# A change to a kernel

A Trainium2 kernel in raw Bass. Each change is traced through the code before it is run; then its result is given, and at the end why.

## The inputs

From the reference program:

~~~python
D_MODEL = 1024
BATCH = 1
SEQ = 256
DEPTH = 2
CTX_LEN = 256
GRID_W = 64
POOL_GROUPS = 4
POOL_WINDOWS = (2, 4, 8, 16)
POOL_GROUP_DIM = 64
POOL_WIDTH = POOL_GROUPS * POOL_GROUP_DIM
NA_HEADS = 4
NA_HEAD_DIM = 64
NA_WIDTH = NA_HEADS * NA_HEAD_DIM
NA_WIN_ROWS = 8
NA_WIN_COLS = 16
NA_QCOLS = 16
NA_KCOLS = NA_QCOLS + NA_WIN_COLS
SGU_GROUPS = 4
SGU_GROUP_DIM = 64
SGU_WIDTH = SGU_GROUPS * SGU_GROUP_DIM
SGU_CHUNK = 128
MLA_HEADS = 4
MLA_Q_RANK = 256
MLA_KV_RANK = 128
MLA_NOPE_DIM = 64
MLA_ROPE_DIM = 32
MLA_V_DIM = 64
MLA_WIDTH = MLA_HEADS * MLA_V_DIM
MLA_SCALE = (MLA_NOPE_DIM + MLA_ROPE_DIM) ** -0.5
ROPE_BASE = 10000.0
ATTN_Q_BLOCK = 128
MIX_WIDTH = POOL_WIDTH + NA_WIDTH + SGU_WIDTH + MLA_WIDTH
IN_A = POOL_WIDTH
IN_B = 3 * NA_WIDTH
IN_C = 2 * SGU_WIDTH
IN_D = MLA_Q_RANK + MLA_KV_RANK + MLA_ROPE_DIM
OFF_B = IN_A
OFF_C = OFF_B + IN_B
OFF_D = OFF_C + IN_C
IN_WIDTH = OFF_D + IN_D
N_EXPERTS = 16
N_EXPERT_GROUPS = 4
TOP_K = 2
D_EXPERT = 256
~~~

The reference program's inputs, by name, type and shape:

~~~text
x: float32 [1, 256, 1024]
c: float32 [1, 1024]
ctx: float32 [1, 256, 1024]
c_ctx: float32 [1024]
ada_w: float32 [2, 1024, 6144]
ada_b: float32 [2, 6144]
norm1_g: float32 [2, 1024]
norm2_g: float32 [2, 1024]
w_in: float32 [2, 1024, 1952]
w_out: float32 [2, 1024, 1024]
pool_w: float32 [2, 4, 64, 64]
pool_s: float32 [2, 256]
na_rpb: float32 [2, 4, 15, 31]
sgu_norm_g: float32 [2, 256]
sgu_w: float32 [2, 4, 128, 128]
sgu_b: float32 [2, 4, 128]
mla_q_norm_g: float32 [2, 256]
mla_w_uq: float32 [2, 256, 384]
mla_kv_norm_g: float32 [2, 128]
mla_w_ukv: float32 [2, 128, 512]
router_w: float32 [1024, 16]
router_b: float32 [16]
moe_w_gate: float32 [2, 16, 1024, 256]
moe_w_up: float32 [2, 16, 1024, 256]
moe_w_down: float32 [2, 16, 256, 1024]
final_g: float32 [1024]
~~~

## The kernel

This version passes the check below. Parts that the changes do not touch are left out, as marked.

~~~python
from contextlib import ExitStack
import numpy as np
import concourse.bass as bass
from concourse import mybir
F32 = mybir.dt.float32
F32R = mybir.dt.float32r
ALU = mybir.AluOpType
ACT = mybir.ActivationFunctionType
AX = mybir.AxisListType
P = 128
D = 1024
KC = D // P
S = 256
T = 2 * S
DEPTH = 2
# ... lines 16 to 32 left out
BW = 256
N_ADA, N_WIN, N_WOUT = 24, 8, 4
# ... lines 35 to 41 left out
C_ID, C_ONE, C_EPS, C_COS, C_SIN, C_FLIP, C_NEGM, C_INV, C_RANK = np.cumsum(
# ... lines 43 to 79 left out
        half, ch = g % 2, g // 2
# ... lines 81 to 86 left out
        for half in range(2):
# ... lines 88 to 93 left out
def build(nc, a, out):
    with ExitStack() as ctx:
# ... lines 96 to 175 left out
        N = Region(area_at, area_size)
# ... lines 177 to 180 left out
        nh = N.sb("nh", [P, 2, T])
        I = Region(area_at + 4096, area_size - 4096)
# ... lines 183 to 222 left out
        h_tok = [nc.alloc_sbuf_tensor_at(f"h_tok{i}", [P, 4, D], F32R, offset=h_at + 4 * KC * T * i) for i in range(2)]
# ... lines 224 to 241 left out
        ident = const[:, C_ID:C_ID + P]
        ones = const[:, C_ONE:C_ONE + P]
        eps = const[:, C_EPS:C_EPS + 1]
        bank = [ctx.enter_context(nc.psum_tensor(f"bank{i}", [P, 512], F32)) for i in range(8)]
# ... lines 246 to 256 left out
        ada_mm, m_row, m_turn, s_mod = sem("ada_mm"), sem("m_row"), sem("m_turn"), sem("s_mod")
# ... lines 258 to 276 left out
        s_const2, s_sel, s_pos, s_more, q_tok, q_ta, q_td = (sem(n) for n in (
            "s_const2", "s_sel", "s_pos", "s_more", "q_tok", "q_ta", "q_td"))
# ... lines 279 to 298 left out
        DENSE = E * rounds_before(DEPTH - 1)
        QUADS = N_ADA // 4
        def raw_of(l, r):
            n = raw_index(l, r)
            return ada_first[n - RAW] if RAW <= n < RAW + EARLY else raw[n % RAW]
        def landed(n):
            if RAW <= n < RAW + EARLY:
                return first_in[n - RAW], 16
            return loaded[n % RAW], 16 * (n // RAW + (n < RAW or n % RAW >= EARLY))
        def wide(block):
            return block[:, :, :].rearrange("p (k g) n -> p k (g n)", k=2)
        def quad(q):
            return [(q // QUADS, 4 * (q % QUADS) + g) for g in range(4)]
        W_COLS = [6, 7, 5, 4, 0, 1, 2, 3]
# ... lines 313 to 320 stand in the diff
        ORDER = []
        for l in range(DEPTH):
            w_in_blocks = [(l, N_ADA + b) for b in range(N_WIN)]
            w_out_blocks = [(l, N_ADA + N_WIN + b) for b in range(N_WOUT)]
            order = quad(0) + quad(1) if l == 0 else []
            for n in range(N_WIN):
                order = order + [w_in_blocks[n]]
                if l == 1 and n == 1:
# ... lines 329 to 335 stand in the diff
        def streams(l):
            return 2 if l < DEPTH - 1 else 1
        def split_index(l, r):
            return blocks_before(l) + l * SPLIT_PER_LAYER + r - N_ADA
        def raw_index(l, r):
            for n in range(DEPTH):
                before = blocks_before(n) + n * N_MOE + sum(len(o) for o in ORDER[:n])
                if (l, r) in ORDER[n]:
                    return before + ORDER[n].index((l, r))
            assert r == N_ADA + N_WIN + N_WOUT
            return blocks_before(l) + l * N_MOE + sum(len(o) for o in ORDER[:l + 1])
        def block_cols(r):
            return IN_W - 7 * BW + ROPE if r == N_ADA + 1 else BW
        def slot_of(r):
            return W_SLOT[r - N_ADA] if r < N_ADA + N_WIN else OUT_SLOT[r - N_ADA - N_WIN]
        def attention_jobs(l):
            jobs = [("na", pair, t) for pair in range(HEADS // 2) for t in (0, 1)]
            if streams(l) == 2:
                jobs += [("na", pair, t) for pair in range(HEADS // 2) for t in (2, 3)]
            jobs += [("mla", pair, t) for pair in range(HEADS // 2) for t in (0, 1)]
            if streams(l) == 2:
                jobs += [("mla", pair, t) for pair in range(HEADS // 2) for t in (2, 3)]
            return jobs
        SMALL = 11
        SUM_BANK = [6, 3, 7, 3, 7]
        def roots_before(i):
            return i + (3 if i > 2 else 0)
        def units_before(l):
            return sum(len(combine_units(n)) for n in range(l))
        X_BANK = [4, 5, 6, 7, 1, 2, 4, 5]
# ... lines 366 to 373 stand in the diff
        def strips(l, c):
            return [2 * s + c % 2 for s in range(2)] if streams(l) == 2 else [c % 4]
        JOBS = 16
        MIX_ORDER = [0, 1, 2, 3, 6, 4, 5, 7]
        MIX_BANK = {0: 0, 1: 1, 4: 7, 5: 2}
        MIX_PLACE = {0: 1, 1: 2, 4: 3, 5: 4}
        def mixed_by(l, c):
            kind, pair = ("na", c - 2) if c < 4 else ("mla", c - 6)
            return l * JOBS + max(i for i, job in enumerate(attention_jobs(l)) if job[0:2] == (kind, pair)) + 1
        def part_after(l, i):
            p = i - FIRST_PART[l]
            if 0 <= p < 2 * PARTS:
                return p
            return None
# ... lines 388 to 397 left out
                return q % RAW, q // RAW + 1
            q = 3 * j + (role if role < 2 else 5) - 1
            return q % RAW, i + (q // RAW + 1)
        def before(role, i, j):
            if isinstance(i, int) and 2 * i + j == 0:
                return 0
            return nth(role, i, j - 1)
        def round_start(l, k):
            m = rounds_before(l) + k
            r = N_ADA + N_WIN + N_WOUT
            s0 = split_index(l, r) + k * N_MOE
            n0 = raw_index(l, r) + k * N_MOE
            assert n0 % RAW == 0
# ... lines 411 to 416 stand in the diff
            return block[:, :, :].rearrange("p (r c) n -> p r c n", r=2)[:, :, c, :]
        def order(role, e):
            return nth(role, e // 2, e % 2)
        def rounds(eng, l, one_round, skip, finish=None, rest=None):
            first = []
            def read_first():
                eng.wait_ge(s_more, l + 1)
                first.append(eng.value_load(more[0:1, 0:1], min_val=0, max_val=1))
            def one_more(k):
                finish(k - 1)
                one_round(k)
                if k + 1 < ROUNDS[l]:
                    last_or_more(k + 1, eng.value_load(more[0:1, k:k + 1], min_val=0, max_val=1))
# ... lines 430 to 474 left out
        def _(sp):
# ... lines 476 to 483 left out
            def load_block(l, p):
# ... lines 485 to 491 left out
                if r < N_ADA + N_WIN:
                    src, c0 = w_in[bl], W_COLS[r - N_ADA] * BW
                    w = min(BW, IN_W - c0)
                else:
                    src, c0, w = w_out[bl], (r - N_ADA - N_WIN) * BW, BW
                sp.dma_start(raw_of(bl, r)[:, :, 0:w],
                             src[:, c0:c0 + w].rearrange("(k p) n -> p k n", p=P)).then_inc(loaded[n % RAW], 16)
# ... lines 499 to 527 left out
            for l in range(DEPTH):
                for p in range(RAW, len(ORDER[l])):
                    if p == ORDER[l].index((l, N_ADA + (4 if l else 3))):
# ... lines 531 to 535 left out
                def one_round(k, l=l):
# ... lines 537 to 561 left out
                    def store_tokens():
                        for half in range(2):
                            cs = slice(half * 512, (half + 1) * 512)
                            sp.wait_ge(q_ta, l * KC + 4 * (half + 1))
# ... lines 566 to 610 left out
        def _(pool):
# ... lines 612 to 651 left out
            for l in range(DEPTH):
# ... lines 653 to 682 left out
                if l == 0:
                    pool.wait_ge(s_bcast, 32)
                    pool.wait_ge(s_ident, 16)
                    for s in range(2):
                        ins = pool.tensor_tensor(strip_sum[:, s, :], ident[:, 64 * s:64 * s + E], ident[:, 64 * s + 32:64 * s + 32 + E], ALU.add)
                    then(ins)
                    pool.tensor_tensor(strip_sum[:, 2, :], strip_sum[:, 0, :], strip_sum[:, 1, :], ALU.add)
                pool.wait_ge(s_mod, QUADS * l + 5)
# ... lines 691 to 766 left out
        def _(act):
# ... lines 768 to 770 left out
            def split(l, r):
# ... lines 772 to 786 left out
                act.activation(w_hi[slot][:, :, 0:w], raw[n % RAW][:, :, 0:w], ACT.Copy).then_inc(split_hi, 1)
            def split_part(l, p):
# ... lines 789 to 797 left out
                ins = act.activation(w_hi[slot][:, ks, :], raw[n % RAW][:, ks, :], ACT.Copy)
                ins.then_inc(split_hi if ks.stop == KC else part_hi, 1)
            def norm(i, width, which, l):
                ns = width // S
                if i == 0:
# ... lines 803 to 805 left out
                    act.activation(fold_t[:, :, :].rearrange("p t n -> p (t n)"), bank[6][:, :], ACT.Copy).then_inc(n_fold, 1)
# ... lines 807 to 816 left out
                else:
# ... lines 818 to 826 left out
                    def fold(t):
                        act.wait_ge(n_suu, before + 2 * t + 2)
                        act.activation(fold_t[:, t, :], bank[2][:, t * P:(t + 1) * P], ACT.Copy).then_inc(n_fold, 1)
# ... lines 830 to 840 left out
                            square(2 * t - 1)
                    root(nt - 2)
                    fold(nt - 1)
                    root(nt - 1)
                if i == 0:
                    act.wait_ge(s_ident, 16)
                if i != 2:
                    act.activation(col[:, 0:width // P], bank[SUM_BANK[i]][:, 0:width // P], ACT.Sqrt, bias=eps,
                                   scale=1.0 / (32 * D) if i == 0 else 1.0 / D).then_inc(n_root, 1)
                if i == 0:
                    split(l, N_ADA)
                if which == 1:
                    act.wait_ge(r_sc, l + 1)
                    act.activation(score[:, 0:width // P, :], score[:, 0:width // P, :], ACT.Sigmoid).then_inc(r_sg, 1)
# ... lines 855 to 861 stand in the diff
                        if k >= 2:
                            act.wait_ge(q_tok, l * KC + k - 1)
                        for s in range(ns):
                            act.activation(nh[:, k % 2, s * S:(s + 1) * S], nsq[:, k % 4, s * S:(s + 1) * S], ACT.Identity,
                                           bias=mod_of[l][:, s, 24 + k:24 + k + 1], scale=amp[:, 1, s, k:k + 1]).then_inc(n_h[i], 1)
                        if k:
                            high(k - 1)
                    high(KC - 1)
                    return
                act.wait_ge(s_mod, QUADS * l + 2)
                for k in range(KC):
                    if k == SPLIT_THIRD:
                        split(l, N_ADA + HL - 1)
                    if i == 0 and k == 1:
# ... lines 876 to 879 left out
                    for s in range(ns):
                        act.activation(nh[:, k % 2, s * S:(s + 1) * S], nx[:, k % 2, s * S:(s + 1) * S], ACT.Identity,
                                       bias=mod_of[l][:, s, k:k + 1], scale=amp[:, 0, s, k:k + 1]).then_inc(n_h[i], 1)
                    act.wait_ge(n_h[i], ns * (k + 1))
                    act.activation(h_hi[:, k, 0:width], nh[:, k % 2, 0:width], ACT.Copy).then_inc(n_hi, 1)
# ... lines 885 to 902 left out
            for l in range(DEPTH):
                ns = streams(l)
                nt, width = 2 * ns, ns * S
                if l == 0:
                    for k in range(1, KC, 2):
                        act.wait_ge(s_xt, k + 1)
                        act.activation(x_t[:, k, :], bank[X_BANK[k]][:, :], ACT.Copy).then_inc(s_xev, 1)
# ... lines 910 to 917 left out
                for n in range(N_WIN):
# ... lines 919 to 924 left out
                    if n == 1:
                        act.activation(kv_low[:, :], bank[2][:, :], ACT.Copy)
# ... lines 927 to 933 left out
                    if n == 5:
                        for c in range(2):
                            last = act.activation(q_na[:, c, 0:width], bank[2 + c][:, 0:width], ACT.Copy, scale=NA_SCALE)
# ... lines 937 to 939 left out
                    if n == 2:
                        act.wait_ge(s_wt, l + 1)
                        act.activation(sgu_wt[:, :, :].rearrange("p g n -> p (g n)"), bank[5][:, :], ACT.Copy).then_inc(s_wte, 1)
# ... lines 943 to 947 left out
                    if n == 4:
                        for pair in range(2):
                            act.wait_ge(s_up, l * 7 + pair + 1)
                            for h2 in range(2):
                                ins = act.activation(q_mla[0:NOPE, 2 * pair + h2, 0:width], bank[4 + pair][NOPE * h2:NOPE * h2 + NOPE, 0:width],
                                                     ACT.Copy, scale=MLA_SCALE)
                            ins.then_inc(s_qe, 1)
                        if ns == 2:
                            act.wait_ge(s_up, l * 7 + 3)
                            for h in range(HEADS):
                                ins = act.activation(q_mla[NOPE:QK, h, S:T], bank[6][ROPE * h:ROPE * h + ROPE, S:T], ACT.Copy, scale=MLA_SCALE)
                            ins.then_inc(s_qe, 1)
                    if n == 6:
                        act.wait_ge(s_up, l * 7 + 5)
                        act.activation(k_mla[0:NOPE, 0, :], bank[4][0:NOPE, :], ACT.Copy)
                        act.activation(k_mla[0:NOPE, 1, :], bank[4][NOPE:P, :], ACT.Copy).then_inc(s_ke, 1)
                    if n == 6:
                        act.wait_ge(s_bias, 3 * l + 1)
                        act.wait_ge(s_go, l + 1)
                        act.activation(flip[:, :], const[:, C_FLIP:C_FLIP + P], ACT.Copy)
                        act.activation(bias_hi[:, :, :, :], na_bias[:, :, :, :], ACT.Copy).then_inc(s_bias, 1)
                    if n == 7:
                        act.activation(v_na[:, 0:2, :].rearrange("p t n -> p (t n)"), bank[2][:, :], ACT.Copy).then_inc(proj_ea, 1)
                        act.wait_ge(s_up, l * 7 + 6)
                        act.activation(k_mla[0:NOPE, 2, :], bank[4][0:NOPE, :], ACT.Copy)
                        act.activation(k_mla[0:NOPE, 3, :], bank[4][NOPE:P, :], ACT.Copy).then_inc(s_ke, 1)
                        act.wait_ge(s_up, l * 7 + 7)
                        act.activation(v_mla[:, 0:2, :].rearrange("p t n -> p (t n)"), bank[5][:, :], ACT.Copy)
                        act.activation(v_mla[:, 2:4, :].rearrange("p t n -> p (t n)"), bank[6][:, :], ACT.Copy).then_inc(s_ve, 1)
# ... lines 977 to 980 left out
                for i in range(n_jobs + 2):
# ... lines 982 to 989 left out
                    if 1 <= i <= n_jobs:
# ... lines 991 to 993 left out
                        act.activation(prob[q % 3][:, 0, 0:nk], prob[q % 3][:, 0, 0:nk], ACT.Copy,
                                       scale=stat[:, q % 4, 2, 0:1]).then_inc(t_na, 1)
                    if i >= 2:
# ... lines 997 to 1001 left out
                        act.activation(prob_t[q % 2][:, 0, 0:nkt, :].rearrange("p k n -> p (k n)"), bank[4][:, 0:nkt * P],
                                       ACT.Copy).then_inc(t_pa, 1)
# ... lines 1004 to 1006 left out
                for c in MIX_ORDER:
# ... lines 1008 to 1014 left out
                    act.activation(h_hi[:, c, 0:width], src, ACT.Identity if c < 2 else ACT.Copy, scale=scale).then_inc(m_hi, 1)
                act.dma_start(const2[:, :], a["const2"]).then_inc(s_const2, 16)
                def split_expert(l, k, role, i, j, last=False):
# ... lines 1018 to 1028 left out
                    act.activation(w_hi[slot][:, :, :], raw[q][:, :, :], ACT.Copy).then_inc(split_hi, 1)
# ... lines 1030 to 1034 left out
                def one_round(k, at_end=None, l=l):
                    m, s0, n0 = round_start(l, k)
                    def rows_out(i, j):
# ... lines 1038 to 1040 left out
                        act.activation(y_sb[par][:, 0:512], bank[6][:, :], ACT.Copy)
                        act.activation(y_sb[par][:, 512:1024], bank[7][:, :], ACT.Copy).then_inc(q_ya, 1)
                    def first_rows(half):
                        act.wait_ge(x_first_mm, half + 1)
                        act.activation(x_row[0][:, half * 512:(half + 1) * 512], bank[6 + half][:, :], ACT.Copy).then_inc(x_first, 1)
                    def tokens_in(i, j, half=None):
# ... lines 1047 to 1051 left out
                        for b in range(2) if half is None else (half,):
                            ins = act.activation(xg_hi[:, 4 * b:4 * b + 4, sl],
                                                 bank[2 * (j % 2) + b][:, :].rearrange("p (c n) -> p c n", n=SLOTS), ACT.Copy)
                        ins.then_inc(x_first_hi if half == 0 else x_hi, 1)
                    def step(i, j, e):
                        if e is None or 2 <= e < E:
                            rows_out(i, j - 2)
                        if e is None or 1 <= e <= E:
# ... lines 1060 to 1063 left out
                            act.activation(ht_hi[(j - 1) % 2][:, :, :].rearrange("p f n -> p (f n)"), bank[5][:, 0:2 * SLOTS],
                                           ACT.Copy).then_inc(q_th, 1)
# ... lines 1066 to 1098 left out
                def dense_round(k, at_end=None, l=l):
                    m, s0, n0 = round_start(l, k)
                    for e in range(E + 1):
                        if e == E - 1 and at_end:
                            at_end()
                        if e < 2:
                            for half in range(2):
                                act.wait_ge(g_hi, DENSE + 4 * k + 2 * e + half + 1)
                                for b in range(2):
                                    ins = act.activation(pair_hi[e][:, 4 * half + 2 * b:4 * half + 2 * b + 2, :].rearrange("p k n -> p (k n)"),
                                                         bank[2 * half + b][:, :], ACT.Copy)
# ... lines 1110 to 1114 left out
                        if e == 1:
                            act.wait_ge(d_tp, k + 1)
                            act.activation(onehot_t[:, 0:2, :].rearrange("p g n -> p (g n)"), bank[6][:, :], ACT.Copy).then_inc(d_ta, 1)
                        if e >= 1:
# ... lines 1119 to 1121 left out
                            act.wait_ge(used, (order(2, e - 3) if e >= 3 else 0) + s0)
                            act.activation(ht_hi[(e - 1) % 2][:, :, :].rearrange("p f n -> p (f n)"), bank[5][:, 0:2 * SLOTS],
                                           ACT.Copy).then_inc(q_th, 1)
# ... lines 1125 to 1128 left out
                        if e < E:
                            act.wait_ge(used, order(1, e) + s0)
# ... lines 1131 to 1134 left out
                def dense_rows(g, k, l=l):
# ... lines 1136 to 1138 left out
                    for n in range(2):
                        if g == 3 and n == 0:
                            act.wait_ge(d_half, k + 1)
                        else:
                            act.wait_ge(used, order(2, 4 * g + 3) + s0)
                        act.activation(y_hi[:, n * 512:(n + 1) * 512], bank[6 + n][:, :], ACT.Copy).then_inc(d_yh, 1)
# ... lines 1145 to 1154 left out
        def _(pe):
# ... lines 1156 to 1166 left out
            def rows_of(dst, column, n):
                for t in range(n):
                    ap = column[:, t:t + 1].to_broadcast([P, P])
                    ins = pe.transpose(dst[:, t * P:(t + 1) * P], ap, ident)
                return ins
            def modulate_rows(q, dst, k):
                l, j = quad(q)[k // 2]
# ... lines 1174 to 1183 left out
            def turn(q, dst):
                pe.wait_ge(m_row, q + 1)
                rows = rows_buffer(q)
                for c in range(2):
                    ins = pe.transpose(dst[:, BW + c * P:BW + (c + 1) * P], rows[:, q % 2, c * P:(c + 1) * P], ident)
                ins.then_inc(m_turn, 1)
            def norm(i, width):
                n = width // P
                if i == 0:
# ... lines 1193 to 1208 left out
                    turn(0, bank[START_BANK[0]])
# ... lines 1210 to 1212 left out
                if i == 0:
                    for k in range(4, KC):
                        modulate_rows(1, bank[START_BANK[1]], k)
                    turn(1, bank[START_BANK[1]])
            def combine(l, u):
# ... lines 1218 to 1226 left out
                for c in range(4):
                    k = 4 * half + c
                    ins = pe.transpose(bank[4 + u % 3][:, c * P:(c + 1) * P], y_back[:, t, 0, k * P:(k + 1) * P], ident)
# ... lines 1230 to 1253 left out
            def tile_row(t):
                pe.wait_ge(n_rstd, roots_before(2) + t + 1)
                pe.transpose(bank[7][:, t * P:(t + 1) * P], rstd[:, t:t + 1].to_broadcast([P, P]), ident).then_inc(n_bc, 1)
            gate_and_up = bank[4][:, :].rearrange("p (r n) -> p r n", r=2)
            pe.wait_ge(s_ident, 16)
            def rest(k):
                for c in range(KC):
                    pe.wait_ge(d_x, KC * (k - 1) + c + 1)
                    for t in range(2):
                        ins = pe.transpose(tile_half(t, c // 4)[:, (c % 4) * P:(c % 4 + 1) * P], x_t[:, c, t * P:(t + 1) * P], ident)
                    ins.then_inc(f_y, 1)
            for l in range(DEPTH):
                ns = streams(l)
                nt, width = 2 * ns, ns * S
                if l == 0:
                    pe.wait_ge(s_xin, 64)
                    for k in range(KC):
                        if k >= 6:
                            pe.wait_ge((s_xevd, s_xev)[k % 2], 1)
                        for t in range(4):
                            ins = pe.transpose(bank[X_BANK[k]][:, t * P:(t + 1) * P], x_tok[t][:, k * P:(k + 1) * P], ident)
                        ins.then_inc(s_xt, 1)
                    pe.wait_ge(s_vecin, 32)
                    pe.transpose(bank[0][:, 0:112], raw_vec[0][0:112, :], ident[0:112, 0:112])
                    pe.transpose(bank[0][:, 112:N_VEC], raw_vec[1][0:N_VEC - 112, :], ident[0:N_VEC - 112, 0:N_VEC - 112]).then_inc(s_xt, 1)
                else:
                    modulate(IN_GAP[0], bank[GAP_BANK[0]])
                    turn(IN_GAP[0], bank[GAP_BANK[0]])
# ... lines 1282 to 1286 left out
                def by_feature(n, dst, c0, m, width, l=l):
                    s = W_SLOT[n]
                    for k in range(KC):
                        ins = product(dst[0:m, 0:width], w_hi[s][:, k, c0:c0 + m], w_lo[s][:, k, c0:c0 + m],
# ... lines 1291 to 1308 left out
                def after_block(n, l=l):
                    if n == 2:
                        pe.wait_ge(s_small, l * (16 * SMALL) + 16 * SMALL)
                        for g in range(4):
                            ins = pe.transpose(bank[5][:, g * P:(g + 1) * P], sgu_w[:, g, :], ident)
                        ins.then_inc(s_wt, 1)
                        pe.wait_ge(proj_ea, l * 6 + 2)
                        if l:
                            pe.wait_ge(s_mod, IN_GAP[1] + 1)
# ... lines 1318 to 1357 left out
                if l == 0:
                    pe.wait_ge(s_mod, 2)
                for n in range(N_WIN):
# ... lines 1361 to 1368 left out
                    def between(n=n):
                        if l and n == 2:
                            turn(IN_GAP[1], bank[GAP_BANK[1]])
                        if n - 1 in AFTER_BLOCK[l]:
                            turn(AFTER_BLOCK[l][n - 1], bank[7])
# ... lines 1374 to 1400 left out
                    if n in AFTER_BLOCK[l]:
                        q = AFTER_BLOCK[l][n]
                        if q > min(AFTER_BLOCK[l].values()):
                            pe.wait_ge(s_mod, q)
# ... lines 1405 to 1408 left out
                def scores(i, l=l):
# ... lines 1410 to 1415 left out
                    if i == jobs.index(("mla", 0, 0)):
# ... lines 1417 to 1435 left out
                def turn_prob(q, l=l):
# ... lines 1437 to 1439 left out
                    for hd in range(2):
# ... lines 1441 to 1443 left out
                        for kt in range(4 if jobs[q][2] < 2 else 2):
                            ins = pe.transpose(bank[4 + hd][:, kt * P:(kt + 1) * P], prob[q % 3][:, hd, kt * P:(kt + 1) * P], ident)
# ... lines 1446 to 1460 left out
                def mix(c, l=l, nt=nt, width=width):
# ... lines 1462 to 1464 left out
                    else:
                        for t in range(nt):
                            ins = pe.transpose(dst[:, t * P:(t + 1) * P], sgu_v[:, t, (c % 2) * P:(c % 2 + 1) * P], ident)
                    ins.then_inc(m_ps, 1)
                pe.wait_ge(s_bias, 3 * l + 3)
                pe.wait_ge(proj_ea, l * 6 + 6)
                pe.wait_ge(proj_ed, l * 5 + 5)
                for i in range(n_jobs + 3):
                    if i < n_jobs:
                        scores(i)
                    if 2 <= i < n_jobs + 2:
                        turn_prob(i - 2)
                    if i >= 3:
# ... lines 1478 to 1491 stand in the diff
                        mix(4)
                    if i == n_jobs + 1:
                        pe.wait_ge(t_ex, 2 * (j0 + n_jobs))
                        mix(5)
                def norm_step(k, l=l):
                    if IN_NORM[l]:
                        if k == 0:
                            pe.wait_ge(s_mod, IN_NORM[l])
                        modulate_rows(IN_NORM[l], bank[NORM_BANK], k)
                def router_strips(c, l=l, ns=ns):
                    for s, g in enumerate(strips(l, c)):
                        ins = pe.matmul(bank[1][32 * g:32 * g + E, 0:S], rwa[:, c, s, :], x_t[:, c, s * S:(s + 1) * S],
                                        start=(c < 4 // ns), stop=(c >= KC - 4 // ns))
                    return ins
                for b in range(N_WOUT):
# ... lines 1507 to 1509 left out
                    for c in range(2):
# ... lines 1511 to 1515 left out
                        if b == N_WOUT - 1 and c == 0:
# ... lines 1517 to 1521 left out
                            for t in range(nt):
                                pe.matmul(bank[0][:, t * E:(t + 1) * E], col[0:E, 56 + t // 2:57 + t // 2].to_broadcast([E, P]),
                                          ident[0:E, 0:E], start=True, stop=True)
# ... lines 1525 to 1550 left out
                norm_step(2)
                norm_step(3)
                def positions(l=l, nt=nt):
                    pe.wait_ge(s_const2, 16 * (l + 1))
                    pe.wait_ge(s_sel, l + 1)
                    chosen, ne = (sel, E) if l < DEPTH - 1 else (grank, 4)
                    pe.matmul(bank[0][:, 0:nt * ne], const2[:, C2_TRI:C2_TRI + P], chosen[:, 0:nt, :], start=True, stop=False,
                              skip_group_check=True)
                    for d in range(1, nt + 1):
                        ins = pe.matmul(bank[0][:, d * ne:(nt + 1) * ne], ones, chosen[:, 0:nt + 1 - d, :], start=False, stop=(d == nt),
                                        skip_group_check=True)
                    ins.then_inc(s_pos, 1)
                for k in range(KC):
                    pe.wait_ge(n_h[2 * l + 1], ns * (k + 1))
# ... lines 1565 to 1573 stand in the diff
                    if k < 4:
                        norm_step(4 + k)
                def wait_copies(part, half, l=l):
                    if part == 0:
                        pe.wait_ge(q_ta, l * KC + 4 * (half + 1))
                    else:
                        pe.wait_ge(q_td, 8 if half else 6)
                def one_round(k, at_end=None, l=l, nt=nt):
                    m, s0, n0 = round_start(l, k)
                    def first_rows(half):
                        pe.wait_ge(q_p, 1)
                        for t in range(nt):
                            ins = pe.matmul(bank[6 + half][:, :], onehot[:, t, 0:SLOTS].bitcast(F32), h_full[:, t, half * 512:(half + 1) * 512],
                                            start=(t == 0), stop=(t == nt - 1))
                        ins.then_inc(x_first_mm, 1)
                    def row_numbers(i, dst):
                        source = onehot_b if k == 0 and isinstance(i, int) and i == 1 else onehot
                        pe.wait_ge(q_p, i + (m * (E // 2) + 1))
                        for j in range(2):
                            for t in range(nt):
                                ins = pe.matmul(dst[:, 4 * j:4 * j + 4], source[:, t, j * SLOTS:(j + 1) * SLOTS],
                                                row_of[:, t, bass.ds(2 * i + j, 1), :].rearrange("p a n -> p (a n)"),
                                                start=(t == 0), stop=(t == nt - 1), skip_group_check=True)
                        ins.then_inc(i_mm, 1)
                    def tokens(i, j, half=None):
# ... lines 1599 to 1602 left out
                        for b in range(2) if half is None else (half,):
                            for c in range(4):
                                ins = pe.transpose(bank[2 * (j % 2) + b][:, c * SLOTS:(c + 1) * SLOTS],
                                                   x_row[j % 2][:, (4 * b + c) * P:(4 * b + c + 1) * P], ident)
# ... lines 1607 to 1621 left out
                    def step(i, j, e):
                        if e is None or e >= 2:
                            down(i, j - 2, e if e is None else e - 2)
                        if e is None or 1 <= e <= E:
# ... lines 1626 to 1629 left out
                            if e == 1 and k == 0:
                                pe.wait_ge(s_mod, IN_NORM[0] + 1)
                            for f in range(2):
                                ins = pe.transpose(bank[5][:, f * P:(f + 1) * P], hid_m[:, f * P:(f + 1) * P], ident)
                            ins.then_inc(q_t, 1)
                        if e is None or 0 < e < E - 1:
                            if j == 1 and (e is None or e < E - 4):
                                pe.wait_ge(i_row, i + (m * (E // 2) + 3))
                            tokens(i, j + 1)
                        if e is None or e < E:
                            for role in range(2):
# ... lines 1641 to 1650 left out
                                if role == 1 and e == 0:
                                    if k == 0:
                                        tokens(0, 0, 1)
                                    pe.wait_ge(i_row, m * (E // 2) + 2)
                                    tokens(i, j + 1)
# ... lines 1656 to 1665 left out
                    if k == 0:
                        pe.wait_ge(q_ta, KC)
                        first_rows(0)
                    row_numbers(0, bank[0])
                    if k == 0:
                        turn(IN_NORM[l], bank[NORM_BANK])
# ... lines 1672 to 1674 left out
                    tokens(0, 0, None if k else 0)
# ... lines 1676 to 1685 left out
                def dense_round(k, at_end=None, l=l, nt=nt):
                    m, s0, n0 = round_start(l, k)
                    def gather(i, part):
                        for half in range(2):
# ... lines 1690 to 1694 left out
                                pe.wait_ge(x_lo, DENSE + 4 * k + half + 1)
                            for c in range(4 * half, 4 * half + 4):
                                for t in range(nt):
                                    ins = pe.matmul(bank[c // 2][:, (c % 2) * 2 * SLOTS:(c % 2 + 1) * 2 * SLOTS],
                                                    h_tok[part][:, t, c * P:(c + 1) * P],
                                                    onehot_g[:, t, 2 * i * SLOTS:(2 * i + 2) * SLOTS],
                                                    start=(t == 0), stop=(t == nt - 1))
                            ins.then_inc((g_hi, g_lo)[part], 1)
                    pe.wait_ge(q_p, DENSE // 2 + k + 1)
                    if k:
                        pe.wait_ge(d_x, KC * k)
                    for e in range(E + 1):
                        if e == E - 1 and at_end:
# ... lines 1708 to 1713 stand in the diff
                                for t in range(nt):
                                    ins = pe.matmul(bank[5][:, 4 * g:4 * g + 4], onehot_g[:, t, g * SLOTS:(g + 1) * SLOTS].bitcast(F32),
                                                    gates[:, t, 4 * g:4 * g + 4], start=(t == 0), stop=(t == nt - 1))
                            ins.then_inc(d_gp, 1)
                        if e == 1:
                            for g in range(4):
                                for t in range(nt):
                                    ins = pe.transpose(bank[6 + g // 2][:, (g % 2) * S + t * P:(g % 2) * S + (t + 1) * P],
                                                       onehot_g[:, t, g * SLOTS:(g + 1) * SLOTS].bitcast(F32), ident)
                            ins.then_inc(d_tp, 1)
                        if e >= 2:
                            dense_down(e - 2, k)
                            if e - 2 >= 4 and (e - 2) % 4 == 0:
# ... lines 1727 to 1729 left out
                        if e >= 1:
# ... lines 1731 to 1736 left out
                            for f in range(2):
                                ins = pe.transpose(bank[5][:, f * P:(f + 1) * P], hid_m[:, f * P:(f + 1) * P], ident)
                            ins.then_inc(q_t, 1)
                        if e < E:
                            for role in range(2):
                                pe.wait_ge(split_lo, order(role, e) + s0)
# ... lines 1743 to 1752 left out
                def dense_down(e, k, l=l):
                    m, s0, n0 = round_start(l, k)
                    pe.wait_ge(split_lo, order(2, e) + s0)
# ... lines 1756 to 1795 left out
        def _(dve):
# ... lines 1797 to 1819 left out
            def take_rows(q, src):
                dve.wait_ge(ada_mm, q + 1)
                if q >= 2:
                    dve.wait_ge(m_turn, q - 1)
                rows = rows_buffer(q)
                dve.tensor_copy(rows[:, q % 2, :], src[:, 0:BW]).then_inc(m_row, 1)
            def take_modulation(q, src):
                dve.wait_ge(m_turn, q + 1)
                l, v = q // QUADS, q % QUADS
                m = v * KC
                for s in range(2):
                    ins = dve.tensor_tensor(mod_of[l][:, s, m:m + KC].rearrange("p (g c) -> p g c", c=2),
                                            src[:, BW:2 * BW].rearrange("p (c g r) -> p g c r", c=2, r=32)[:, :, :, s],
                                            vec[:, V_ADAB + 48 * l + m:V_ADAB + 48 * l + m + KC].rearrange("p (g c) -> p g c", c=2), ALU.add)
                if v in (1, 4):
                    then(ins)
                    gain = V_N1 if v == 1 else V_N2
                    for s in range(2):
                        ins = dve.scalar_tensor_tensor(amp[:, v // 4, s, :], mod_of[l][:, s, m:m + KC], 1.0,
                                                       vec[:, gain + KC * l:gain + KC * (l + 1)], ALU.add, ALU.mult)
                ins.then_inc(s_mod, 1)
                dve.wait_ge(s_mod, q + 1)
            def norm(i, width, before_modulation=None):
# ... lines 1843 to 1845 left out
                if i == 0:
                    take_rows(0, bank[START_BANK[0]])
# ... lines 1848 to 1853 left out
                def low(k):
                    dve.wait_ge(n_hi, i // 2 * KC + k + 1)
                    dve.tensor_tensor(h_lo[:, k, 0:width], nh[:, k % 2, 0:width], h_hi[:, k, 0:width].bitcast(F32),
# ... lines 1857 to 1908 left out
            for l in range(DEPTH):
# ... lines 1910 to 1918 left out
                else:
                    for r in range(HL - 1):
                        split(l, N_ADA + r)
                    take_rows(IN_GAP[0], bank[GAP_BANK[0]])
                    take_modulation(IN_GAP[0], bank[GAP_BANK[0]])
# ... lines 1924 to 1930 left out
                def before_modulation():
                    take_modulation(0, bank[START_BANK[0]])
                    take_rows(1, bank[START_BANK[1]])
                    take_modulation(1, bank[START_BANK[1]])
                norm(2 * l, T, None if l else before_modulation)
                if l:
                    take_rows(IN_GAP[1], bank[GAP_BANK[1]])
# ... lines 1938 to 1941 left out
                for n in range(N_WIN):
                    if l and n == 2:
                        take_modulation(IN_GAP[1], bank[GAP_BANK[1]])
                    if n - 1 in AFTER_BLOCK[l]:
                        take_modulation(AFTER_BLOCK[l][n - 1], bank[7])
# ... lines 1947 to 2013 left out
                    if n in AFTER_BLOCK[l]:
                        take_rows(AFTER_BLOCK[l][n], bank[7])
# ... lines 2016 to 2023 left out
                    dve.tensor_copy(o_feat[:, c, t * P:(t + 1) * P], bank[6][:, 0:P]).then_inc(t_o, 1)
                def low_mix(c):
                    n = MIX_ORDER.index(c)
                    dve.wait_ge(m_hi, l * KC + n + 1)
                    hi = h_hi[:, c, 0:width].bitcast(F32)
                    if c < 2:
                        v0 = V_PS + 2 * l + c
                        ins = dve.scalar_tensor_tensor(h_lo[:, c, 0:width], bank[MIX_BANK[c]][:, 0:width], vec[:, v0:v0 + 1], hi,
                                                       ALU.mult, ALU.subtract)
                    else:
                        src = bank[MIX_BANK[c]][:, 0:width] if c in MIX_BANK else o_feat[:, c, 0:width]
                        ins = dve.tensor_tensor(h_lo[:, c, 0:width], src, hi, ALU.subtract)
                    ins.then_inc(m_lo, 1)
# ... lines 2037 to 2045 stand in the diff
                        for hd in range(2):
                            dve.wait_ge(t_sc, 2 * (j0 + i) + hd + 1)
                            dve.tensor_reduce(stat[:, i % 4, 0, hd:hd + 1], bank[2 * (i % 2) + hd][:, 0:nk], AX.X, ALU.max,
                                              negate=True).then_inc(t_mx, 1)
                    if 1 <= i <= n_jobs:
                        q = i - 1
                        nk = T if jobs[q][2] < 2 else S
                        dve.wait_ge(t_ex, 2 * (j0 + q + 1))
                        dve.reciprocal(stat[:, q % 4, 2, :], stat[:, q % 4, 1, :]).then_inc(t_rc, 1)
                        dve.wait_ge(t_rc, j0 + q + 1)
                        dve.tensor_scalar(prob[q % 3][:, 1, 0:nk], prob[q % 3][:, 1, 0:nk], stat[:, q % 4, 2, 1:2], None,
                                          ALU.mult).then_inc(t_nb, 1)
                    if i >= 2:
# ... lines 2059 to 2106 left out
                dve.tensor_copy(col[0:E, 56:58], bank[0][0:E, 0:2]).then_inc(r_ce, 1)
                dve.wait_ge(w_half, l + 1)
                add_gated(6, bank[6], 2, o_ev)
                dve.wait_ge(used, done(l, N_ADA + N_WIN + 3))
                add_gated(7, bank[7], 2, o_ev)
                dve.wait_ge(r_lt, l + 1)
                dve.tensor_copy(logit_t[:, :], bank[1][:, 0:S]).then_inc(r_le, 1)
                i = 2 * l + 1
                dve.wait_ge(n_root, roots_before(i) + 1)
                dve.reciprocal(rstd[:, 0:nt], col[:, 0:nt]).then_inc(n_rstd, 1)
                dve.wait_ge(n_bc, roots_before(i) + 1)
                def scaled(k):
                    if k >= 4:
                        dve.wait_ge(n_h[i], ns * (k - 3))
# ... lines 2121 to 2127 stand in the diff
                ne = E if l < DEPTH - 1 else 4
                def take_positions():
                    dve.wait_ge(s_pos, l + 1)
                    then(dve.tensor_copy(placed[:, 0:nt + 1, 0:ne], bank[0][:, 0:(nt + 1) * ne].rearrange("p (t e) -> p t e", e=ne)))
                    dst, of = (sl, se) if l < DEPTH - 1 else (slot_g[:, :, :], grank[:, 0:nt, :])
                    then(dve.scalar_tensor_tensor(dst, placed[:, 0:nt, 0:ne], 1.0, of, ALU.add, ALU.mult))
                    then(dve.tensor_scalar(dst, dst, -1.0, None, ALU.add))
                    if l < DEPTH - 1:
                        one_hot(0)
                    else:
                        dense_one_hot(0)
                def rows_of_choices():
                    tok = const2[:, C2_TOK:C2_TOK + nt][:, :, None].to_broadcast([P, nt, E])
                    dve.wait_ge(s_const2, 16 * (l + 1))
# ... lines 2142 to 2185 left out
                rank_of_four(g2, gr, cmp[:, 0:nt, 0:4], lambda d: None)
                by_group = gr.rearrange("p t g -> p (t g)")[:, :, None].to_broadcast([P, 4 * nt, 4])
                chosen = dve.tensor_scalar(gr, gr, 0.5, None, ALU.is_lt)
                if l < DEPTH - 1:
                    then(chosen)
                    dve.tensor_tensor(four(se), four(rk), by_group, ALU.mult).then_inc(s_sel, 1)
                else:
                    chosen.then_inc(s_sel, 1)
                    dve.wait_ge(s_sel, l + 1)
                    then(dve.tensor_tensor(four(se), four(rk), by_group, ALU.mult))
                if l < DEPTH - 1:
                    rows_of_choices()
                    take_positions()
                else:
# ... lines 2200 to 2205 stand in the diff
                    one_hot(1)
                    take_rows(IN_NORM[l], bank[NORM_BANK])
# ... lines 2208 to 2213 stand in the diff
                    for k in range(1, ROUNDS[l]):
                        ins = dve.tensor_scalar(col[:, 60 + k:61 + k], col[:, 60:61], k * SLOTS + 0.5, None, ALU.is_gt)
                    then(ins)
                    dve.tensor_copy(more[:, 0:ROUNDS[l] - 1], col[:, 61:60 + ROUNDS[l]]).then_inc(s_more, 1)
                def one_round(k, at_end=None, l=l):
                    m, s0, n0 = round_start(l, k)
                    def tokens_in(i, j, half=None):
                        if half == 0:
                            dve.wait_ge(x_first_hi, 1)
                        else:
                            dve.wait_ge(x_hi, 2 * i + (m * E + j + 1))
                        sl = slice(j % 2 * SLOTS, (j % 2 + 1) * SLOTS)
                        for b in range(2) if half is None else (half,):
# ... lines 2227 to 2259 left out
                    if k == 0:
                        take_modulation(IN_NORM[l], bank[NORM_BANK])
# ... lines 2262 to 2352 left out
    for half in range(2):
# ... lines 2354 to 2365 left out
~~~

## The check

Each version is built for the chip and then run in the instruction-level simulator with its race detector on. The run must end, and the outputs must be finite and agree with the reference within bounds. A version can fail by a data race, a semaphore race, a deadlock, NaN or inf, wrong values, a read of memory that it has not written, or a refusal by the build. The simulator fills memory that was never written with NaN and refuses most reads of bytes that still belong to an earlier tile.

## Change 1, to the kernel above

~~~diff
--- before.py
+++ after.py
@@ -313,8 +313,8 @@
         W_SLOT = [0, 1, 2, 0, 1, 0, 1, 0]
         OUT_SLOT = [0, 1, 2, 1]
         AFTER_BLOCK = [{2: 2, 3: 3, 4: 4, 5: 5, 6: 6}, {}]
-        IN_ATTENTION = [7, 11]
-        IN_NORM, NORM_BANK = [8, None], 5
+        IN_ATTENTION = [7, None]
+        IN_NORM, NORM_BANK = [8, 11], 5
         IN_GAP, GAP_BANK = [9, 10], [0, 6]
         SPLIT_AFTER = [{1: (3,)}, {1: (3,), 2: (4,), 3: (5,), 4: (6,), 5: (7,)}]
         SPLIT_FIRST = [{3: 4, 4: 5, 5: 6, 6: 7}, {}]
@@ -329,7 +329,7 @@
                     order = order + quad(IN_GAP[0]) + quad(IN_GAP[1])
                 if n in AFTER_BLOCK[l]:
                     order = order + quad(AFTER_BLOCK[l][n])
-            order = order + quad(IN_ATTENTION[l]) + w_out_blocks
+            order = order + (quad(IN_ATTENTION[l]) if IN_ATTENTION[l] else []) + w_out_blocks
             ORDER.append(order + quad(IN_NORM[l]) if IN_NORM[l] else order)
         def rows_buffer(q):
             return norm_row if q in IN_NORM else gap_row if q in IN_GAP else mod_row
@@ -366,8 +366,9 @@
         START_BANK = [0, 3]
         FIRST_PART = [3, 1]
         PARTS = 4
-        TOK_BANK = [[4, 6, 1, 2, 3, 4, 7, 2], [4, 5, 6, 1, 2, 3, 7, 4]]
-        LOW_FIRST, LOW_LATER = [0, 3, 4, 5], [1, 2, 6, 7]
+        TOK_BANK = [[4, 6, 1, 2, 3, 4, 7, 2], [4, 6, 1, 2, 3, 4, 7, 6]]
+        TOK_HALF = [[0] * 8, [0, 0, 0, 0, 0, 1, 0, 1]]
+        LOW_FIRST, LOW_LATER = [0, 2, 3, 4], [1, 5, 6, 7]
         SPLIT_THIRD = 5
         SQUARE_AT = [0, 1, 2, 3, 1, 2, 3, 1]
         SUM_STEPS = 2
@@ -411,6 +412,9 @@
             return m, s0, n0 // RAW
         def dealt(tokens, nt, k):
             return tokens[:, 0:nt, :].rearrange("p t (r c f) -> p t r c f", r=2, c=4)[:, :, k // 4, :, k % 4 * 32:(k % 4 + 1) * 32]
+        def tok_place(l, k, width):
+            c0 = TOK_HALF[l][k] * S
+            return bank[TOK_BANK[l][k]][:, c0:c0 + width]
         def turned(src, width):
             return src[:, 0:width].rearrange("p (t f c) -> p t c f", c=4, f=32)
         def gate_up(block, c):
@@ -855,7 +859,7 @@
                     def high(k):
                         act.wait_ge(q_tok, l * KC + k + 1)
                         tokens = h_full if l < DEPTH - 1 else h_tok[0]
-                        act.activation(dealt(tokens, width // P, k), turned(bank[TOK_BANK[l][k]], width), ACT.Copy).then_inc(q_ta, 1)
+                        act.activation(dealt(tokens, width // P, k), turned(tok_place(l, k, width), width), ACT.Copy).then_inc(q_ta, 1)
                     act.wait_ge(s_mod, QUADS * l + 5)
                     for k in range(KC):
                         act.wait_ge(n_x, i * KC + k + 1)
@@ -1478,14 +1482,14 @@
                         values(i - 3)
                     if i == 0 and 7 in AFTER_BLOCK[l]:
                         turn(AFTER_BLOCK[l][7], bank[7])
-                    if i == 1:
+                    if IN_ATTENTION[l] and i == 1:
                         pe.wait_ge(s_mod, IN_ATTENTION[l])
                         modulate(IN_ATTENTION[l], bank[7])
-                    if i == 2:
+                    if IN_ATTENTION[l] and i == 2:
                         turn(IN_ATTENTION[l], bank[7])
                     if i == n_jobs:
                         pe.wait_ge(s_pool, l + 1)
-                        pe.wait_ge(s_mod, IN_ATTENTION[l] + 1)
+                        pe.wait_ge(s_mod, IN_NORM[l])
                         pe.wait_ge(t_ex, 2 * (j0 + n_jobs - 1))
                         mix(0)
                         mix(1)
@@ -1565,9 +1569,9 @@
                     if k == 6:
                         pe.wait_ge(n_x, (2 * l + 2) * KC)
                     if TOK_BANK[l][k] in TOK_BANK[l][0:k]:
-                        pe.wait_ge(q_td if l == DEPTH - 1 else q_ta, TOK_BANK[l].index(TOK_BANK[l][k]) + 1)
+                        pe.wait_ge(q_ta, l * KC + TOK_BANK[l].index(TOK_BANK[l][k]) + 1)
                     for t in range(nt):
-                        ins = pe.transpose(bank[TOK_BANK[l][k]][:, t * P:(t + 1) * P], nh[:, k % 2, t * P:(t + 1) * P], ident)
+                        ins = pe.transpose(tok_place(l, k, width)[:, t * P:(t + 1) * P], nh[:, k % 2, t * P:(t + 1) * P], ident)
                     ins.then_inc(q_tok, 1)
                     if k == KC - 3:
                         positions()
@@ -1708,6 +1712,9 @@
                             at_end()
                         if e < 2:
                             gather(e, 0)
+                        if e == 0 and k == 0:
+                            turn(IN_NORM[l], bank[NORM_BANK])
+                            pe.wait_ge(s_mod, IN_NORM[l] + 1)
                         if e == 0:
                             pe.wait_ge(s_ga, 1)
                             for g in range(4):
@@ -2037,9 +2044,9 @@
                 for i in range(n_jobs + 2):
                     if i == 1 and 7 in AFTER_BLOCK[l]:
                         take_modulation(AFTER_BLOCK[l][7], bank[7])
-                    if i == 2:
+                    if IN_ATTENTION[l] and i == 2:
                         take_rows(IN_ATTENTION[l], bank[7])
-                    if i == 3:
+                    if IN_ATTENTION[l] and i == 3:
                         take_modulation(IN_ATTENTION[l], bank[7])
                     if i < n_jobs:
                         nk = T if jobs[i][2] < 2 else S
@@ -2121,7 +2128,7 @@
                     dve.tensor_tensor(nsq[:, k % 4, 0:width], x_t[:, k, 0:width], bank[7][:, 0:width], ALU.mult).then_inc(n_x, 1)
                 def low(k):
                     dve.wait_ge(q_ta, l * KC + k + 1)
-                    dve.tensor_tensor(dealt(h_tok[1], nt, k), turned(bank[TOK_BANK[l][k]], width),
+                    dve.tensor_tensor(dealt(h_tok[1], nt, k), turned(tok_place(l, k, width), width),
                                       dealt(h_tok[0], nt, k).bitcast(F32), ALU.subtract).then_inc(q_td, 1)
                 se, sl, ro, ga = sel[:, 0:nt, :], slot[:, 0:nt, :], row[:, 0:nt, :], gates[:, 0:nt, :]
                 rk, cm = rank[:, 0:nt, :], cmp[:, 0:nt, :]
@@ -2200,6 +2207,7 @@
                     for k in LOW_FIRST:
                         low(k)
                     take_positions()
+                    take_rows(IN_NORM[l], bank[NORM_BANK])
                     for k in LOW_LATER:
                         low(k)
                 if l < DEPTH - 1:
@@ -2208,6 +2216,7 @@
                     row_numbers(0, 0, bank[0])
                 else:
                     gates_of_tokens()
+                    take_modulation(IN_NORM[l], bank[NORM_BANK])
                 split_expert(l, 0, 1, 0, 0)
                 def further_rounds_and_rows(l=l, nt=nt, ne=ne, se=se, cm=cm, ro=ro, ga=ga):
                     then(dve.tensor_reduce(col[:, 60:61], placed[:, nt, 0:ne], AX.X, ALU.max))
~~~

### Trace

1. The diff, hunk by hunk.
 - `IN_ATTENTION`, `IN_NORM`: quad 11 (layer 1, v=5) moves from attention (bank 7) to the norm (bank 5, `norm_row`).
 - `ORDER`: layer 1's quad 11 now follows `w_out_blocks`.
 - `TOK_BANK`, `TOK_HALF`, `LOW_FIRST`, `LOW_LATER`: new layer 1 placement, with half-bank strips.
 - `tok_place`: helper giving the bank and column offset.
 - ACT `high`, PE transposes, DVE `low`: use the helper.
 - PE attention: guards for None; the wait before `mix(0)` becomes `s_mod >= IN_NORM[l]`.
 - PE reuse wait: `q_ta` in both layers, instead of `q_td` in layer 1.
 - `dense_round`: `turn` and an `s_mod` wait at e=0, k=0.
 - DVE attention: guards for None.
 - DVE routing tail: `take_rows` after `take_positions`, `take_modulation` after `gates_of_tokens`.

2. Quad numbering. `QUADS = 24 // 4 = 6`, so layer 1 owns quads 6 to 11. Layer 1 does 9 and 10 in the gaps, then 11. `take_rows(11)` waits `m_turn >= 10`, already met by quads 0 to 10. Before `mix(0)`, layer 0 waits 8, as before (7+1). Layer 1 waits 11, which means quads 0 to 10 are finished. ACT's `s_mod, QUADS*l+5` is 11 too, so the norm does not wait for quad 11. Quad 11 has v=5, outside `(1, 4)`, so no `amp` depends on it. The early waits are reachable.

3. ORDER length. Layer 1 keeps the same number of blocks, so `raw_index` for the experts is unchanged and `n0 % RAW == 0` holds. `raw_index` looks up positions, so each block's ring slot follows the new order. SP's release waits are left out.

4. Bank 5 in layer 1. `norm_step(k)` now runs with `modulate_rows(11, bank[5], k)`, the last at loop trip k=3. Could a token transpose hit bank 5? The old list had 5 at k=1; the new list `[4, 6, 1, 2, 3, 4, 7, 6]` has none. `positions` uses bank 0. `turn` waits `m_row >= 12`, then writes columns 256:512. The next printed user of bank 5 is the `gates` product, after `pe.wait_ge(s_mod, 12)`, which `take_modulation` meets once its reads complete. Bank 5 is ordered.

5. Could the new waits form a cycle? PE finishes quad 11's products at k=3, reaches k=5 and calls `positions`, needing `s_sel`. DVE increments `s_sel` before the lows. `LOW_FIRST` needs `q_ta` at most 13, which ACT reaches with `high(4)`, before `positions` is needed. `take_positions` waits `s_pos`, then makes the one-hots; `take_rows(11)` needs `ada_mm >= 12`, already issued. PE's gather needs `q_p`, then `turn` needs `m_row` 12, which DVE gives without PE's gather. `LOW_LATER` needs `q_ta` 16, from ACT after PE's k=7. `gates_of_tokens` precedes `take_modulation`, which needs `m_turn` 12 from PE's `turn`, and PE then waits `s_mod` 12. Nothing printed closes a cycle.

6. Strip arithmetic. In layer 1 `width = 256`, `S = 256`. k=0 uses bank 4 columns 0:256, k=5 uses 256:512; k=1 uses bank 6 0:256, k=7 uses 256:512. PE writes 128 columns for t=0 and t=1, inside 256. ACT and DVE use the same helper. Layer 0 has offset 0 and width 512, as before. No column is shared.

7. First occupancy of moved banks. Bank 6 at k=1 was last read by `add_gated(6, bank[6], ...)`; banks 1 and 7 by `logit_t` and `scaled`. DVE issues those before `n_x`, or PE waits on all of `n_x` at k=6; ACT waits `n_x` before `n_h`, and PE waits `n_h`. Bank 3, k=4, held the norm's sums, read by the Sqrt before `n_root`, which precedes `rstd`. These are ordered.

8. Do the lows finish before gather overwrites? Gather uses banks 0 to 3. k=2, 3, 4 hold banks 1, 2, 3, all in `LOW_FIRST`, and DVE releases `q_p` through `take_positions` after them. This matches the former [0, 3, 4, 5], whose banks were 4, 1, 2, 3. Gate and up use bank 4 at e=0: `low(0)` and `low(5)` precede `take_modulation`, and PE waits `s_mod` 12 first. Banks 6 and 7 are first used at e=1, later still.

9. `wait_copies(1, 0)` asks `q_td >= 6`. The order is 0, 2, 3, 4, 1, 5, 6, 7. Half 0 needs k=0..3, all complete at the fifth; half 1 needs 8. The constants remain sufficient.

10. Same-bank reuse. PE at k=5 waits `q_ta >= 8 + 0 + 1 = 9`; at k=7 it waits 10. So ACT is out of the lower half. Is DVE? `low(0)` also waits only 9, and nothing orders it against PE's k=5 write to bank 4's upper half. Likewise `low(1)` and PE's k=7 in bank 6. Bytes are disjoint and start on a transpose does not erase data: the Trainium skill's PSUM page says only bits are cleared over a zero region, and transposes accumulate nothing. Values survive. The same page warns, though, that accesses of two engines to one bank and quadrant at the same time collide even at different columns.

11. Would these meet in time? PE k=5 comes as soon as `nh` k=5 is ready. `low(0)` sits behind the router's rank and selection operations on DVE, after `s_sel`, and PE's k=5 transposes are two short ones issued before `positions` waits for that `s_sel`. `low(1)` follows `take_positions`, the one-hots and `take_rows`, while PE needs only k=6 and k=7 after `s_pos`. Actual overlap looks unlikely, although not excluded by a semaphore. In layer 0's block n=4, ACT reads bank 6 columns S:T only, which suggests another engine reads the remaining columns of that bank. That reader is left out. A column-based check accepts step 10; a logical bank-based check would not.

12. `norm_row` is taken at index 11 % 2 = 1, where quad 8 used 0. Its declaration and its region are left out. DVE writes it before PE reads, through `m_row`.

13. Weighing. No certain fault appears in values, counts or deadlock. The riskiest access is PE's k=5 transpose into bank 4's upper half beside DVE's `low(0)`. It is closed for bytes by `c0 = TOK_HALF[l][k] * S` and likely by timing, but not by a wait. The forecast is a pass, with a bank conflict as the main alternative.

Verdict before the run: it passes the check (chance of passing: 64 in 100).

### Result

The version failed with a data race.

~~~text
PsumBankConflict: PSUM bank conflict (core 0): DVE READ(bank4) and the earlier PE WRITE(bank4) both use PSUM bank 4, partitions 0-31, and nothing orders them: the earlier instruction is PE instruction #3297 and engine DVE is only synchronized with PE instructions through #3277.
Prior Instruction I-10540 :  PE Matmult out=[dt.float32@bank4_set+384:[[512, 128], [1, 128]]] in=[dt.float32@const_49_set:[[1538, 128], [1, 128]], dt.float32@nh_112_set+640:[[1024, 128], [1, 128]]] start_tensor_calc=True stop_tensor_calc=True is_transpose=True tile_size=(128, 128) tile_position=(0, 0)  update:S[q_tok]++1
Current Instruction I-14434 : DVE TensorTensor wait:S[q_ta]>=9 out=[dt.float32r@h_tok1_157_set:[[4096, 128], [1024, 2], [128, 4], [1, 32]]] in=[dt.float32@bank4_set:[[512, 128], [128, 2], [1, 4], [4, 32]], dt.float32@h_tok0_156_set:[[4096, 128], [1024, 2], [128, 4], [1, 32]]] op=AluOpType.subtract  update:S[q_td]++1
~~~

## Trying a fix

Step 10 found this fault: `low(0)` waits only `q_ta` 9 and reads columns 0:256 of bank 4, while the `k=5` transpose, written at +384, is unordered against it. `low(1)` and `k=7` share the slip in bank 6.

~~~diff
--- before.py
+++ after.py
@@ -369,5 +369,5 @@
         TOK_BANK = [[4, 6, 1, 2, 3, 4, 7, 2], [4, 6, 1, 2, 3, 4, 7, 6]]
         TOK_HALF = [[0] * 8, [0, 0, 0, 0, 0, 1, 0, 1]]
-        LOW_FIRST, LOW_LATER = [0, 2, 3, 4], [1, 5, 6, 7]
+        LOW_FIRST, LOW_LATER = [0, 1, 2, 3, 4], [5, 6, 7]
         SPLIT_THIRD = 5
         SQUARE_AT = [0, 1, 2, 3, 1, 2, 3, 1]
@@ -1570,5 +1570,5 @@
                         pe.wait_ge(n_x, (2 * l + 2) * KC)
                     if TOK_BANK[l][k] in TOK_BANK[l][0:k]:
-                        pe.wait_ge(q_ta, l * KC + TOK_BANK[l].index(TOK_BANK[l][k]) + 1)
+                        pe.wait_ge(q_td if l == DEPTH - 1 else q_ta, TOK_BANK[l].index(TOK_BANK[l][k]) + 1)
                     for t in range(nt):
                         ins = pe.transpose(tok_place(l, k, width)[:, t * P:(t + 1) * P], nh[:, k % 2, t * P:(t + 1) * P], ident)
~~~

In layer 1 PE waits `q_td` 1 before `k=5` and 2 before `k=7`; with the new order these count `low(0)` and `low(1)`, which themselves follow ACT. The first five lows need `q_ta` at most 13, so no printed cycle arises, and `wait_copies` still holds. A left-out DVE wait before `s_sel`, or the unseen place of `norm_row` and ring waits for quad 11, could still fail. Chance of passing: 77 in 100.

The patched version passed the check.

The run confirms that the two edits together satisfy the check; the patched version was not run on a chip. It cures the fault: `low(0)` is finished before k=5 and `low(1)` before k=7, and ACT's `high(5)` and `high(7)` follow through `q_tok`. PE gives up running k=5 beside `low(0)`, and `take_positions` now also follows `low(1)`. Neither edit was run alone. The printed lines show no other pair of token accesses to banks 4 and 6 in layer 1 that is left without an order.

## Why change 1 failed

Two engines' accesses to one PSUM bank and quadrant need an order, whatever the columns. The rule comes from the message and the Trainium skill's PSUM page, which says that an overlap on the chip raises `PSUM_COLLISION` and can return wrong data. Whether these accesses overlap in time there was not run.

Before the change, layer 1 reused a bank only at k=7, bank 4, and PE's `q_td` 1 there covered `low(0)`.

The trace in hindsight. Step 10 found the pair and stated that "nothing orders it"; step 11 then set it aside with "Actual overlap looks unlikely", and step 13 called it "closed for bytes ... and likely by timing". Timing is not an order. Step 10's disjoint bytes did not answer the bank rule it quoted, and step 11's inference from layer 0's ACT read of bank 6 columns S:T rested on an unseen reader.

The removed `q_td` wait deserved its own step: it counted DVE's reads, where `q_ta` counts ACT's copies. Putting it back is not enough for bank 6: with `LOW_FIRST` at [0, 2, 3, 4], a wait for `q_td` 2 would count `low(2)`, so the patched version also moves `low(1)` to second place.

Steps 10 and 11 also missed that, in the failing version, `low(0)` and ACT's `high(5)` read bank 4 with no order between them.

To carry over. When a change packs two blocks into halves of one PSUM bank, or swaps a reuse wait from one reader's semaphore to another's, require a wait chain between every pair of different engines touching that bank and quadrant, in one direction or the other. Neither disjoint columns nor expected timing supplies it.
